# A change to a kernel

A Trainium2 kernel in Tile for eight cores. Each change is traced through the code before it is run; then its result is given, and at the end why.

## The inputs

From the reference program:

~~~python
D_MODEL = 1024
BATCH = 1
SEQ = 1024
DEPTH = 1
BRANCH_WIDTH = D_MODEL // 2
N_BRANCH = 3
FOX_HEAD_DIM = 64
FOX_HEADS = BRANCH_WIDTH // FOX_HEAD_DIM
FOX_BLOCK = 128
FOX_FORGET_BIAS = 2.0
ML_HEADS = 4
ML_DV = BRANCH_WIDTH // ML_HEADS
ML_DQK = ML_DV // 2
ML_CONV = 4
ML_CHUNK = 128
HG_HEADS = 4
HG_DV = BRANCH_WIDTH // HG_HEADS
HG_DK = 128
HG_CHUNK = 64
N_EXPERTS = 64
N_GROUPS = 8
TOPK_GROUPS = 4
TOP_K = 8
D_FF_EXPERT = D_MODEL // 4
D_FF_SHARED = D_MODEL // 4
ROUTE_SCALE = 2.5
MOE_BLOCK = 256
EPS = 1e-6
IN_SPLITS = (
    FOX_HEADS * FOX_HEAD_DIM, FOX_HEADS * FOX_HEAD_DIM, FOX_HEADS * FOX_HEAD_DIM, FOX_HEADS,
    2 * ML_HEADS * ML_DQK, ML_HEADS * ML_DV, ML_HEADS, ML_HEADS, ML_HEADS * ML_DV,
    HG_HEADS * HG_DK, HG_HEADS * HG_DK, HG_HEADS * HG_DV, HG_HEADS * HG_DV,
    N_BRANCH * D_MODEL,
)
kernel_name = "hybrid_fox_mlstm_hgrn2_moe_adaln"
~~~

The reference program's inputs, by name, type and shape, before any split over the cores:

~~~text
x: bfloat16 [1, 1024, 1024]
c: bfloat16 [1, 1024]
ada_w: bfloat16 [1, 1024, 6144]
ada_b: bfloat16 [1, 6144]
norm1_g: bfloat16 [1, 1024]
norm2_g: bfloat16 [1, 1024]
w_in: bfloat16 [1, 1024, 8208]
fox_bf: bfloat16 [1, 8]
fox_q_g: bfloat16 [1, 64]
fox_k_g: bfloat16 [1, 64]
mlstm_conv: bfloat16 [1, 4, 512]
mlstm_bi: bfloat16 [1, 4]
mlstm_bf: bfloat16 [1, 4]
mlstm_norm_g: bfloat16 [1, 512]
hgrn_lower_bounds: bfloat16 [1, 512]
hgrn_norm_g: bfloat16 [1, 512]
w_branch: bfloat16 [1, 3, 512, 1024]
w_out: bfloat16 [1, 1024, 1024]
router_w: bfloat16 [1, 1024, 64]
router_bias: bfloat16 [1, 64]
exp_w1: bfloat16 [1, 64, 1024, 256]
exp_w3: bfloat16 [1, 64, 1024, 256]
exp_w2: bfloat16 [1, 64, 256, 1024]
sh_w1: bfloat16 [1, 1024, 256]
sh_w3: bfloat16 [1, 1024, 256]
sh_w2: bfloat16 [1, 256, 1024]
~~~

## The kernel

This version passes the check below. Parts that the changes do not touch are left out, as marked.

~~~python
import contextlib
import numpy as np
import ml_dtypes
import concourse.bass as bass
import concourse.tile as tile
from concourse import mybir
from concourse.kernels.custom_comms.mesh import (
    tile_mesh_allgather_device,
    tile_mesh_alltoall_device,
    tile_mesh_reducescatter_device,
)
F32 = mybir.dt.float32
BF = mybir.dt.bfloat16
F16 = mybir.dt.float16
I32 = mybir.dt.int32
U32 = mybir.dt.uint32
U16 = mybir.dt.uint16
AF = mybir.ActivationFunctionType
OP = mybir.AluOpType
AX = mybir.AxisListType
RG = [list(range(8))]
EPS = 1e-6
NEG = -1e30
O_FQ, O_FK, O_FV, O_FF = 0, 512, 1024, 1536
O_MQ, O_MK, O_MV, O_MI, O_MF, O_MO = 1544, 1800, 2056, 2568, 2572, 2576
O_HF, O_HQ, O_HI, O_HG, O_G = 3088, 3600, 4112, 4624, 5136
NB = 15
NB_MIN = 13
LEVELS = (64, 32, 16, 8, 4, 2, 1)
def input_shard_spec():
    return {}
def _consts():
    s = np.arange(128)
    S, T = s[:, None], s[None, :]
    bf = ml_dtypes.bfloat16
    eye = np.eye(128, dtype=np.float32)
    masks = np.zeros((128, 6, 32), dtype=np.uint16)
    p, q = s[:, None] % 32, np.arange(32)[None, :]
    for i, h in enumerate(LEVELS[2:]):
        masks[:, i, :] = (p // (2 * h) == q // (2 * h)) & ((p // h) % 2 == 0) & ((q // h) % 2 == 1)
    masks[:, 5, :] = p == q
    B = np.zeros((128, 9, 128), dtype=np.float32)
# ... lines 43 to 54 left out
    return {
        "eyef": eye, "eyeb": eye.astype(bf), "masks": masks, "bmat": B.astype(np.float16),
        "negT": neg, "neg": np.ascontiguousarray(neg.T), "tri": (S <= T).astype(np.float32),
        "iota": np.tile(np.repeat(s.astype(np.float16), 16), (128, 1)), "tris": (S < T).astype(bf),
        "moec": np.concatenate([
            np.arange(8)[None, :] * 128 + S + 1.0, np.tile(128 * (7.0 - np.arange(8)), (128, 1)), np.tile(128 * np.arange(8) + 1.0, (128, 1)),
            1025.0 + S, np.tile(np.arange(64) + 0.0, (128, 1))], axis=1).astype(np.float32),
        "oh24": np.concatenate([onehot] * 3, axis=0).astype(bf), "bd": bd,
    }
def kernel(tc, ins, outs):
# ... lines 65 to 67 left out
    C = {k: nc.inline_tensor(v, name="cst_" + k) for k, v in _consts().items()}
    V, A, T, G, S = nc.vector, nc.scalar, nc.tensor, nc.gpsimd, nc.sync
    def dma(o, i):
        S.dma_start(out=o, in_=i)
    def kp(ap):
        return ap.rearrange("(k p) c -> p k c", p=128)
    x = ins["x"][0]
    w_in = kp(ins["w_in"][0])
    es = contextlib.ExitStack()
    with es:
# ... lines 78 to 80 left out
        drp = es.enter_context(tc.tile_pool(name="drp", bufs=1, space=bass.MemoryType.DRAM))
        h2d = drp.tile([1024, 1024], BF, name="h2d")
        yd = drp.tile([1152, 1024], BF, name="yd")
        md = drp.tile([3, 8, 128], F32, name="md")
        def psA(shape, dt=F32, name="pA"):
            return psp.tile(shape, dt, name=name, tag="A", bufs=2)
        def psP(shape, dt=F32, name="pP"):
            return psp.tile(shape, dt, name=name, tag="P", bufs=2)
        def psS(shape, dt=F32, name="pS"):
            return psp.tile(shape, dt, name=name, tag="S", bufs=2)
        def ct(name, shape, dt):
            t = cst.tile(shape, dt, name="c_" + name)
            dma(t[:], C[name][:])
            return t
        hp = contextlib.ExitStack()
        head = hp.enter_context(tc.sbuf_pool(name="head", bufs=1))
        wk = hp.enter_context(tc.sbuf_pool(name="wk", bufs=2))
        xo = head.tile([128, 1024], BF, name="xo")
        dma(xo[:], x[bass.ds(pid * 128, 128), :])
        cond_b = cst.tile([128, 8], BF, name="cond_b")
# ... lines 101 to 103 left out
        adab_t = cst.tile([128, 6], BF, name="adab_t")
        adat = per.tile([128, 6, 8, 128], BF, name="adat", tag="AD")
# ... lines 106 to 109 left out
        n1 = cst.tile([128, 8], BF, name="n1")
        dma(n1[:], ins["norm1_g"][0].rearrange("(k p) -> p k", p=128))
        eps = cst.tile([128, 1], F32, name="eps")
        V.memset(eps[:], EPS)
        one = cst.tile([128, 1], F32, name="one")
        V.memset(one[:], 1.0)
        onesb = cst.tile([128, 128], BF, name="onesb")
        V.memset(onesb[:], 1.0)
        onesf = cst.tile([128, 128], F32, name="onesf")
        V.memset(onesf[:], 1.0)
        wv = per.tile([128, 8, 451], BF, name="wv", tag="SW")
        wqg = per.tile([128, 8192], BF, name="wqg", tag="WO")
        xs = head.tile([128, 514], F32, name="xs")
        WVC = (O_FV, O_MV, O_HI, O_MO, O_HG)
# ... lines 124 to 128 left out
        cs = cst.tile([128, 8], F32, name="cs")
        A.activation(cs[:], cond_b[:], AF.Exp, scale=-1.0)
        junk = wk.tile([128, 1024], BF, name="junk", bufs=1)
        ss = cst.tile([128, 1], F32, name="ss")
        A.activation(junk[:], xo[:], AF.Square, accum_out=ss[:])
        A.activation(ss[:], ss[:], AF.Ln, bias=eps[:], scale=1.0 / 1024)
        A.activation(ss[:], ss[:], AF.Exp, scale=-0.5)
        V.tensor_scalar(cs[:], cs[:], 1.0, None, OP.add)
        V.reciprocal(cs[:], cs[:])
        cond = cst.tile([128, 8], BF, name="cond")
        V.tensor_tensor(cond[:], cs[:], cond_b[:], OP.mult)
        xn = wk.tile([128, 1024], BF, name="xn", tag="t2", bufs=3)
        V.tensor_scalar(xn[:], xo[:], ss[:], None, OP.mult)
        pt = psA([128, 8, 128], BF)
        for k in range(8):
            T.transpose(pt[:, k, :], xn[:, k * 128:(k + 1) * 128], eyeb[:])
        V.tensor_copy(xs[:, 0:512].bitcast(BF), pt[:].rearrange("p a b -> p (a b)"))
        modown = cst.tile([128, 6], F32, name="modown")
        modB = cst.tile([128, 8, 4], F32, name="modB")
        def mods(js, dst):
            for i, j in enumerate(js):
                pm = psA([128, 1])
                for k in range(8):
                    T.matmul(pm[:], lhsT=adaw[j][:, k, :], rhs=cond[:, k:k + 1], start=(k == 0), stop=(k == 7))
                V.tensor_tensor(dst[:, i:i + 1], pm[:], adab_t[:, j:j + 1], OP.add)
        mods((0, 1), xs[:, 512:514])
        xTo = per.tile([128, 8, 128], BF, name="xTo", tag="xTo")
# ... lines 156 to 173 left out
        gb_b = cst.tile([128, 3], BF, name="gb_b")
# ... lines 175 to 177 left out
        fg_b = cst.tile([128, 1], BF, name="fg_b")
        dma(fg_b[0:64, :], ins["fox_q_g"].rearrange("a b -> b a"))
        dma(fg_b[64:128, :], ins["fox_k_g"].rearrange("a b -> b a"))
        cw_b = cst.tile([128, 4], BF, name="cw_b")
# ... lines 182 to 192 left out
        grow = cst.tile([128, 2, 64], BF, name="grow")
# ... lines 194 to 199 left out
        n2 = cst.tile([128, 8], BF, name="n2")
        dma(n2[:], ins["norm2_g"][0].rearrange("(k p) -> p k", p=128))
        rw_b = head.tile([128, 8, 64], BF, name="rw_b")
        dma(rw_b[:], kp(ins["router_w"][0]))
        rbias = per.tile([128, 64], BF, name="rbias")
# ... lines 205 to 207 left out
        wbr = per.tile([128, 12, 1024], BF, name="wbr", tag="big")
        for b in range(3):
            dma(wbr[:, b * 4:(b + 1) * 4, :], kp(ins["w_branch"][0, b]))
        zero = wk.tile([128, 1024], BF, name="zero", tag="t2", bufs=3)
        G.memset(zero[:], 0.0)
        dma(yd[:].rearrange("(a p) f -> p a f", p=128), zero[:].unsqueeze(1).to_broadcast([128, 9, 1024]))
        xg8 = head.tile([128, 8, 514], F32, name="xg8", tag="xE")
        tile_mesh_allgather_device(tc, xg8[:], xs[:], "R p f -> S p R f", replica_groups=RG)
        modA = xg8[:, :, 512:514]
        xnT = xg8[:, :, 0:512].bitcast(BF).rearrange("p r (k t) -> p r k t", k=8)
        a1 = cst.tile([128, 8], F32, name="a1")
        V.scalar_tensor_tensor(a1[:], modA[:, :, 1], 1.0, n1[:], OP.add, OP.mult)
        b1 = cst.tile([128, 8], F32, name="b1")
        V.tensor_copy(b1[:], modA[:, :, 0])
        hT = head.tile([128, 8, 1024], BF, name="hT", tag="hTX")
        for k in range(8):
# ... lines 224 to 226 left out
            else:
                V.tensor_scalar(hk, xnT[:, :, k, :], a1[:, k:k + 1], b1[:, k:k + 1], OP.mult, OP.add)
        def proj(w, c0, m, evac):
            for hf in range(2):
                p = psP([m, 512])
                for k in range(8):
                    T.matmul(p[:], lhsT=w[:, k, c0:c0 + m], rhs=hT[:, k, hf * 512:(hf + 1) * 512], start=(k == 0), stop=(k == 7))
                evac(slice(hf * 512, (hf + 1) * 512), p)
        vt = head.tile([128, 8, 3, 65], BF, name="vt")
        G.memset(vt[:, :, :, 64:65], 1.0)
        tk = head.tile([128, 8, 259], F32, name="tk", tag="tk")
# ... lines 238 to 248 left out
        kaug = head.tile([68, 1024], BF, name="kaug")
        qaug = head.tile([68, 1024], BF, name="qaug")
        G.memset(qaug[64:68, :], 1.0)
        G.memset(qaug[64:65, :], 0.0)
        zc = head.tile([128, 3, 8], F32, name="zc")
        V.tensor_tensor(zc[:], tk[:, :, 256:259].rearrange("p t c -> p c t"), gb_b[:].unsqueeze(2).to_broadcast([128, 3, 8]), OP.add)
        def logsig(dst, src, e):
            A.activation(e, src, AF.Abs)
            A.activation(e, e, AF.Exp, scale=-1.0)
            A.activation(e, e, AF.Ln, bias=one[:])
            V.scalar_tensor_tensor(dst, src, 0.0, e, OP.min, OP.subtract)
        lfc = head.tile([128, 3, 8], F32, name="lfc")
        ec = head.tile([128, 3, 8], F32, name="ec")
        logsig(lfc[:], zc[:], ec[:])
        lfh = head.tile([128, 8, 128], F32, name="lfh")
        eh = head.tile([128, 8, 128], F32, name="eh", tag="f4")
        logsig(lfh[:], tk[:, :, 128:256], eh[:])
        lhi = head.tile([128, 8, 128], F16, name="lhi")
        V.tensor_copy(lhi[:], lfh[:])
        qf = head.tile([128, 1024], BF, name="qf")
        proj(wq, 0, 128, lambda sl, p: V.tensor_copy(qf[:, sl], p[:]))
        fg = cst.tile([128, 1], F32, name="fg")
        V.tensor_scalar(fg[0:64, :], fg_b[0:64, :], 0.125, None, OP.mult)
        V.tensor_copy(fg[64:128, :], fg_b[64:128, :])
        fsq = wk.tile([128, 1024], BF, name="junk", bufs=1)
        V.tensor_tensor(fsq[:], qf[:], qf[:], OP.mult)
        frs = head.tile([128, 1024], F32, name="frs", tag="f4")
# ... lines 276 to 281 left out
        ktmp = wk.tile([128, 1024], BF, name="ktmp", tag="t2", bufs=3)
# ... lines 283 to 285 left out
        E = head.tile([128, 9, 1024], BF, name="E", tag="xE")
# ... lines 287 to 297 left out
        lpre = head.tile([128, 3, 8], F32, name="lpre")
        zer8 = cst.tile([128, 8], F32, name="zer8")
# ... lines 300 to 306 left out
        cum = head.tile([128, 3, 8], F32, name="cum")
        V.tensor_copy(cum[:], pc[:])
        p3 = head.tile([128, 8, 4], BF, name="p3")
        V.memset(p3[:], 1.0)
        r0 = head.tile([128, 8], F32, name="r0")
        V.tensor_scalar(r0[:], cum[:, 0, :], -1.0, None, OP.mult)
        for j in range(3):
            V.tensor_copy(p3[:, :, j + 1], r0[:])
# ... lines 315 to 320 left out
        g = head.tile([128, 8], F32, name="g")
# ... lines 322 to 324 left out
        gTr = head.tile([8, 128], F32, name="gTr")
        V.tensor_copy(gTr[:], pg[:])
        rT = head.tile([8, 128], F32, name="rT")
# ... lines 328 to 330 left out
        rmx = head.tile([1, 8], F32, name="rmx")
        V.tensor_copy(rmx[:], pmx[:])
        mrow = head.tile([1, 9], F32, name="mrow")
# ... lines 334 to 337 left out
        mcb = head.tile([128, 9], F32, name="mcb")
# ... lines 339 to 341 left out
        m8c = head.tile([8, 1], F32, name="m8c")
        V.tensor_copy(m8c[:], pm8[:])
        nMT = head.tile([8, 128], F32, name="nMT")
# ... lines 345 to 347 left out
        nMc = head.tile([128, 8], F32, name="nMc")
        V.tensor_copy(nMc[:], pM[:])
        gn3 = head.tile([128, 2, 3, 8], BF, name="gn3")
        gnr = head.tile([128, 2, 8], F32, name="gnr")
# ... lines 352 to 360 left out
        gn = head.tile([24, 2, 128], BF, name="gn")
        V.tensor_copy(gn[:], pgn[:])
        ex = head.tile([128, 4, 8], F32, name="ex")
# ... lines 364 to 368 left out
        kt = head.tile([128, 8, 128], BF, name="kt")
        kd = head.tile([128, 8, 128], F32, name="kd", tag="f4")
        V.tensor_tensor(kd[:], lfh[:], tk[:, :, 128:256], OP.subtract)
        A.activation(kt[:], kd[:], AF.Exp)
        kh = head.tile([128, 1024], BF, name="kh")
# ... lines 374 to 377 left out
        mpad = head.tile([128, 1032], BF, name="mpad")
        G.memset(mpad[:, 0:8], 0.0)
        proj(wq, 128, 128, lambda sl, p: V.tensor_copy(mpad[:, 8 + sl.start:8 + sl.stop], p[:]))
        qh = head.tile([128, 1024], BF, name="qh")
        proj(wh, 0, 128, lambda sl, p: V.tensor_copy(qh[:, sl], p[:]))
        cwd = head.tile([128, 4, 128], BF, name="cwd")
        cw = cst.tile([128, 4], F32, name="cw")
        G.tensor_copy(cw[:], cw_b[:])
        for j in range(4):
            G.tensor_scalar(cwd[:, j, :], eyeb[:], cw[:, j:j + 1], None, OP.mult)
        mqk = head.tile([128, 1024], BF, name="mqk")
        for hf in range(2):
# ... lines 390 to 395 left out
        sg = wk.tile([128, 1024], BF, name="sg", tag="t2", bufs=3)
        A.activation(sg[:], qh[:], AF.Sigmoid)
        V.tensor_tensor(qh[:], qh[:], sg[:], OP.mult)
        csg = wk.tile([128, 1024], BF, name="csg", tag="t2", bufs=3)
        A.activation(csg[:], mqk[:], AF.Sigmoid)
        V.tensor_tensor(mqk[:], mqk[:], csg[:], OP.mult)
        mk = head.tile([64, 1024], BF, name="mk")
        dma(mk[:], mqk[64:128, :])
        osg = head.tile([128, 8, 2, 64], F32, name="osg")
        A.activation(osg[:].rearrange("p a b c -> p a (b c)"), tk[:, :, 0:128], AF.Sigmoid)
        G.tensor_tensor(osg[:, :, 1, :], osg[:, :, 1, :], tk[:, :, 64:128], OP.mult)
        G.tensor_tensor(osg[:], osg[:], grow[:].unsqueeze(1).to_broadcast([128, 8, 2, 64]), OP.mult)
        mods(range(2, 6), modown[:, 2:6])
        tile_mesh_allgather_device(tc, modB[:], modown[:, 2:6], "R p f -> S p R f", replica_groups=RG)
        ks = E[:, 8, :]
        V.tensor_tensor(ks, kh[:], ks, OP.mult)
        decl = head.tile([128, 8, 1], F32, name="decl")
# ... lines 413 to 418 left out
        st = head.tile([128, 64], F32, name="st")
        V.memset(st[:], 0.0)
        stbs = [None]
        kw = head.tile([128, 8, 64], BF, name="kw")
        pkm = psA([128, 8, 64], BF)
        for t in range(8):
            T.transpose(pkm[:, t, :], mqk[64:128, t * 128:(t + 1) * 128], eyeb[64:128, 64:128])
        V.scalar_tensor_tensor(kw[:], pkm[:], 0.125, win.unsqueeze(2).to_broadcast([128, 8, 64]), OP.mult, OP.mult)
        ms = head.tile([64, 65], F32, name="ms")
        V.memset(ms[:], 0.0)
        msb = [None]
        nmx = head.tile([128, 8], F32, name="nmx")
        nmb = head.tile([128, 8], BF, name="nmb")
        for i in range(8):
            ps = psS([128, 1024])
            n = (i + 1) * 128
            for c0 in range(0, n, 512):
                c1 = min(n, c0 + 512)
                last = c1 == n
                T.matmul(ps[:, c0:c1], lhsT=qaug[:, i * 128:(i + 1) * 128], rhs=kaug[:, c0:c1], start=True, stop=not last)
                if last:
                    T.matmul(ps[:, n - 128:n], lhsT=eyeb[:], rhs=neg[:], start=False, stop=True)
            V.tensor_reduce(nmx[:, i:i + 1], ps[:, 0:n], axis=AX.X, op=OP.max, negate=True)
        for t in range(7):
            pu = psA([128, 64])
            T.matmul(pu[:], lhsT=kst[:, t, :], rhs=vt[:, t, 2, 0:64], start=True, stop=True)
            V.scalar_tensor_tensor(st[:], st[:], decl[:, t, :], pu[:], OP.mult, OP.add)
            sb = head.tile([128, 64], BF, name="stb%d" % t)
            G.tensor_copy(sb[:], st[:])
            stbs.append(sb)
        gsnd = head.tile([128, 8, 3, 128], BF, name="gsnd", tag="gs")
        for i in range(3):
            def ev_g(sl, p, i=i):
                A.activation(gsnd[:, sl.start // 128:sl.stop // 128, i, :], p[:].rearrange("p (s t) -> p s t", t=128), AF.Sigmoid)
            proj(wgt, i * 128, 128, ev_g)
        gT = per.tile([128, 24, 128], BF, name="gT", tag="gT")
# ... lines 455 to 460 left out
        for t in range(7):
# ... lines 462 to 464 left out
            sb = head.tile([64, 65], BF, name="msb%d" % t)
            G.tensor_copy(sb[:], ms[:])
            msb.append(sb)
        X = [E[:, i, :] for i in range(7)]
        khv, qhv = kh[:], qh[:]
        for i, h in enumerate(LEVELS):
            xv, ev, kv, qv = (a.rearrange("p (n two h) -> p n two h", two=2, h=h) for a in (X[i], E[:, i, :], khv, qhv))
            X_ = G if i < 2 else V
# ... lines 473 to 476 left out
        at = head.tile([128, 8, 128], BF, name="at")
        G.memset(at[:], 0.0)
        a32 = head.tile([128, 8, 32], BF, name="a32")
        G.memset(a32[:], 0.0)
        a2 = cst.tile([128, 8], F32, name="a2")
        V.scalar_tensor_tensor(a2[:], modB[:, :, 2], 1.0, n2[:], OP.add, OP.mult)
        col3 = cst.tile([128, 3, 8], F32, name="col3")
# ... lines 484 to 486 left out
        rT3 = cst.tile([8, 3, 128], F32, name="rT3")
# ... lines 488 to 491 left out
        rw = per.tile([128, 8, 64], F32, name="rw", tag="tmp", bufs=2)
        G.tensor_copy(rw[:], rw_b[:])
        rwa = per.tile([128, 8, 64], F32, name="rwa")
        G.tensor_tensor(rwa[:], rw[:], a2[:].unsqueeze(2).to_broadcast([128, 8, 64]), OP.mult)
        A.preload_act_table_set("natural_log_exp_and_others")
        yall = head.tile([128, 8, 196], BF, name="yall")
        yf, ym2, yh2 = yall[:, :, 0:64], yall[:, :, 64:130], yall[:, :, 130:196]
        yin = per.tile([128, 8, 196], BF, name="yin")
        gs2 = head.tile([128, 3, 1024], BF, name="gs2", tag="hTX")
        wm = gs2[:, 0].rearrange("p (a b) -> p a b", a=8)
        pe = psS([128, 8, 128])
        for q4 in range(2):
            t4 = slice(q4 * 4, q4 * 4 + 4)
            T.matmul(pe[:, t4, :], lhsT=gn[:, 0, :], rhs=oh24[:, t4, :], start=True, stop=False)
            for t in range(q4 * 4, q4 * 4 + 4):
                T.matmul(pe[:, t, :], lhsT=oh24[:, t, :], rhs=gn[:, 1, :], start=False, stop=False)
            T.matmul(pe[:, t4, :], lhsT=eyeb[:], rhs=negT[:].unsqueeze(1).to_broadcast([128, 4, 128]), start=False, stop=True)
        A.activation(wm, pe[:], AF.Exp)
        wout = per.tile([128, 8, 1024], BF, name="wout", tag="WO")
# ... lines 511 to 514 left out
        rows3 = per.tile([128, 3, 1024], F32, name="rows3", tag="AD")
# ... lines 516 to 522 left out
        pfa = per.tile([128, 4608], BF, name="pfa", tag="SW")
# ... lines 524 to 536 left out
        ym = head.tile([128, 8, 65], F32, name="ym")
        for hf in range(2):
# ... lines 539 to 546 left out
            if hf == 0:
                V.tensor_copy(ym[:, 0, :], pin[:, 0, :])
                V.tensor_tensor(ym[:, 1:4, :], pit[:, 1:4, :], einter[:, 1:4].unsqueeze(2).to_broadcast([128, 3, 65]), OP.mult)
                V.tensor_tensor(ym[:, 1:4, :], ym[:, 1:4, :], pin[:, 1:4, :], OP.add)
            else:
                V.tensor_tensor(ym[:, hs_, :], pit[:], einter[:, hs_].unsqueeze(2).to_broadcast([128, 4, 65]), OP.mult)
                V.tensor_tensor(ym[:, hs_, :], ym[:, hs_, :], pin[:], OP.add)
        dn = head.tile([128, 8, 1], F32, name="dn")
# ... lines 555 to 559 left out
        sqm = wk.tile([128, 8, 64], F32, name="sqm", bufs=1)
        V.tensor_tensor(sqm[:], yv_, yv_, OP.mult)
        V.tensor_reduce(ym2[:, :, 64:66].bitcast(F32), sqm[:], axis=AX.X, op=OP.add)
        V.tensor_tensor(ym2[:, :, 0:64], yv_, osg[:, :, 0, :], OP.mult)
        for li in range(6):
# ... lines 565 to 591 left out
        sqh = wk.tile([128, 8, 64], F32, name="sqm", bufs=1)
        V.tensor_tensor(sqh[:], yh, yh, OP.mult)
        V.tensor_reduce(yh2[:, :, 64:66].bitcast(F32), sqh[:], axis=AX.X, op=OP.add)
        V.tensor_tensor(yh2[:, :, 0:64], yh, osg[:, :, 1, :], OP.mult)
        for hf in range(2):
# ... lines 597 to 601 left out
            rc = wk.tile([128, 4, 1], F32, name="rc")
            V.reciprocal(rc[:], po[:, :, 64:65])
            V.tensor_tensor(yf[:, hf * 4:hf * 4 + 4, :], po[:, :, 0:64], rc[:].to_broadcast([128, 4, 64]), OP.mult)
        tile_mesh_alltoall_device(tc, yin[:].bitcast(F32), yall[:].bitcast(F32), replica_groups=RG)
        actm.__exit__(None, None, None)
        hp.close()
        E_ = mybir.EngineType
        mm_ = tc.manual_schedule(engines={E_.PE, E_.Pool, E_.DVE, E_.Activation})
        mm_.__enter__()
        moe = es.enter_context(tc.sbuf_pool(name="moe", bufs=1, reuse_waits="tile"))
        mw = es.enter_context(tc.sbuf_pool(name="mw", bufs=2, reuse_waits="tile"))
        w13 = moe.tile([128, 8, 8, 512], BF, name="w13")
        w2s = moe.tile([128, 8, 2, 1024], BF, name="w2s")
        def load_part(g, m):
            if m < 2:
                dma(w13[:, g, :, m * 256:(m + 1) * 256], ins[("exp_w1", "exp_w3")[m]][0].rearrange("e (k p) c -> p e k c", p=128)[:, bass.ds(pid + 8 * g, 1)].rearrange("p e k c -> p (e k) c"))
            else:
                dma(w2s[:, g], ins["exp_w2"][0].rearrange("e (k p) c -> p e k c", p=128)[:, bass.ds(pid + 8 * g, 1)].rearrange("p e k c -> p (e k) c"))
        def load_expert(g):
            for m in range(3):
                load_part(g, m)
# ... lines 623 to 629 left out
        crow = per.tile([128, 64], F32, name="crow")
        A.copy(crow[:], pcr[:])
        ma = per.tile([128, 6144], BF, name="ma", tag="SW")
# ... lines 633 to 636 left out
        ssq = cst.tile([128, 2, 4, 1], F32, name="ssq")
# ... lines 638 to 642 left out
        V.tensor_copy(yr[:, 0].rearrange("p h (two d) -> p h two d", two=2), yin[:, :, 0:64].rearrange("p (h two) d -> p h two d", two=2))
        def yt(b):
            pt = psA([128, 4, 128], BF)
            for i in range(4):
                T.transpose(pt[:, i, :], yr[:, b, i, :], eyeb[:])
            (A.copy if b else V.tensor_copy)(yT[:, b * 4:b * 4 + 4, :], pt[:])
        def ybr(b, hf):
            p = psP([128, 4, 128])
            for i in range(4):
                r = hf * 4 + i
                for k in range(4):
                    T.matmul(p[:, i, :], lhsT=wbr[:, b * 4 + k, r * 128:(r + 1) * 128], rhs=yT[:, b * 4 + k, :], start=(k == 0), stop=(k == 3))
            return p
        def gate(b, hf, p, dst):
            V.tensor_tensor(dst, p[:], gT[:, b * 8 + hf * 4:b * 8 + hf * 4 + 4, :], OP.mult)
        hsl = [slice(0, 4), slice(4, 8)]
        yt(0)
        for b in (1, 2):
            V.tensor_tensor(yr[:, b].rearrange("p h (two d) -> p h two d", two=2), yv2[:, b - 1, :, :, 0:64], ssq[:, b - 1].unsqueeze(3).to_broadcast([128, 4, 2, 64]), OP.mult)
        p = ybr(0, 0)
        yt(1)
# ... lines 664 to 667 left out
        for b in (1, 2):
            for hf in range(2):
                p = ybr(b, hf)
                tmp = per.tile([128, 4, 128], F32, name="tmp", tag="tmp", bufs=2)
# ... lines 672 to 674 left out
        big2 = per.tile([128, 12288], BF, name="big2", tag="big")
        B = big2[:, 0:4096].bitcast(F16).rearrange("p (h c j) -> p h c j", h=2, j=16)
        iota = big2[:, 10240:12288].bitcast(F16).rearrange("p (c j) -> p c j", j=16)
        sw13 = big2[:, 4096:8192].rearrange("p (k c) -> p k c", k=8)
        sw2 = big2[:, 8192:10240].rearrange("p (k c) -> p k c", k=2)
        dma(sw13[:, :, 0:256], kp(ins["sh_w1"][0]))
        dma(sw13[:, :, 256:512], kp(ins["sh_w3"][0]))
        dma(sw2, kp(ins["sh_w2"][0]))
        dma(iota, C["iota"][:].rearrange("p (c j) -> p c j", j=16))
        x1T = ma[:, 0:2048].bitcast(F32).rearrange("p (a b) -> p a b", a=8)
        pw = [psP([128, 4, 128]) for _ in range(2)]
        for hf in range(2):
            for r in range(8):
                p = pw[r // 4]
                for k in range(hf * 4, hf * 4 + 4):
                    T.matmul(p[:, r % 4, :], lhsT=wout[:, k, r * 128:(r + 1) * 128], rhs=mgb[:, k, :], start=(k == 0 and r % 4 == 0), stop=(k == 7 and r % 4 == 3))
        for r in range(8):
            V.scalar_tensor_tensor(x1T[:, r, :], pw[r // 4][:, r % 4, :], modB[:, r, 0:1], xTo[:, r, :], OP.mult, OP.add)
        xsq = ma[:, 2048:3072].rearrange("p (a b) -> p a b", a=8)
        for hf in range(2):
            A.activation(xsq[:, hsl[hf], :], x1T[:, hsl[hf], :], AF.Square)
        pl = psA([128, 64])
        for k in range(8):
            T.matmul(pl[:], lhsT=x1T[:, k, :], rhs=rwa[:, k, :], start=(k == 0), stop=(k == 7))
        pr = psA([128, 1])
        for k in range(8):
            T.matmul(pr[:], lhsT=xsq[:, k, :], rhs=onesb[:, 0:1], start=(k == 0), stop=(k == 7))
        rs2 = moe.tile([128, 1], F32, name="rs2")
        A.activation(rs2[:], pr[:], AF.Ln, bias=eps[:], scale=1.0 / 1024)
        A.activation(rs2[:], rs2[:], AF.Exp, scale=-0.5)
        sc = moe.tile([128, 64], F32, name="sc")
        V.scalar_tensor_tensor(sc[:], pl[:], rs2[:], crow[:], OP.mult, OP.add)
        A.activation(sc[:], sc[:], AF.Exp, scale=-1.0)
        V.tensor_scalar(sc[:], sc[:], 1.0, None, OP.add)
        V.reciprocal(sc[:], sc[:])
        px = psS([128, 8, 128])
        for k in range(8):
            T.transpose(px[:, k, :], x1T[:, k, :], eyef[:])
        pxf = px[:].rearrange("p a b -> p (a b)")
        h2f = ma[:, 3072:5120].bitcast(F32)
        h2t = per.tile([128, 1024], BF, name="h2t", tag="xTo")
        base = moe.tile([128, 1024], F32, name="base")
        ch = moe.tile([128, 8, 8], F32, name="ch")
        V.tensor_tensor(ch[:].rearrange("p a b -> p (a b)"), sc[:], rbias[:], OP.add)
        m8 = moe.tile([128, 8, 8], F32, name="m8")
        for g in range(8):
            V.max(m8[:, g, :], ch[:, g, :])
        gs = moe.tile([128, 8], F32, name="gs")
        V.tensor_tensor(gs[:], m8[:, :, 0], m8[:, :, 1], OP.add)
        g8 = moe.tile([128, 8], F32, name="g8")
        V.max(g8[:], gs[:])
        pen = moe.tile([128, 8, 1], F32, name="pen")
        V.tensor_scalar(pen[:, :, 0], gs[:], g8[:, 3:4], -1e30, OP.is_lt, OP.mult)
        V.tensor_tensor(ch[:], ch[:], pen[:].to_broadcast([128, 8, 8]), OP.add)
        t8 = moe.tile([128, 8], F32, name="t8")
        chf = ch[:].rearrange("p a b -> p (a b)")
        V.max(t8[:], chf)
        wsel = moe.tile([128, 64], F32, name="wsel")
        V.scalar_tensor_tensor(wsel[:], chf, t8[:, 7:8], sc[:], OP.is_ge, OP.mult)
        ws = moe.tile([128, 1], F32, name="ws")
        V.tensor_reduce(ws[:], wsel[:], axis=AX.X, op=OP.add)
        V.reciprocal(ws[:], ws[:])
        wn = moe.tile([128, 8, 8], F16, name="wn")
        V.tensor_scalar(wn[:].rearrange("p c g -> p g c"), wsel[:].rearrange("p (g c) -> p g c", c=8), ws[:], 2.5, OP.mult, OP.mult)
        W = moe.tile([128, 8, 8], F16, name="W")
        tile_mesh_alltoall_device(tc, W[:], wn[:], replica_groups=RG)
        rs2b = moe.tile([128, 1], F32, name="rs2b")
        V.scalar_tensor_tensor(rs2b[:], ws[:], 0.0, rs2[:], OP.mult, OP.add)
        for hf in range(2):
            sl = slice(hf * 512, (hf + 1) * 512)
            V.scalar_tensor_tensor(h2f[:, sl], pxf[:, sl], rs2b[:], a2row[:, sl], OP.mult, OP.mult)
            (V if hf else G).tensor_tensor(h2t[:, sl], h2f[:, sl], sh2row[:, sl], OP.add)
        A.copy(base[:], pxf)
        tile_mesh_allgather_device(tc, h2d[:], h2t[:], "R p f -> S (R p) f", replica_groups=RG)
        w13f = w13[:].rearrange("p e k c -> p (e k c)")
        w2f = w2s[:].rearrange("p e i c -> p (e i c)")
        def st_x(xg):
            pt = psP([128, 8, 128], BF)
            for k in range(8):
                T.transpose(pt[:, k, :], xg[:, k * 128:(k + 1) * 128], eyeb[:])
            xT = mw.tile([128, 8, 128], BF, name="xT", bufs=2)
            A.copy(xT[:], pt[:])
            return xT
        def st_1a(xT, wa):
            ph = psA([128, 512])
            for k in range(8):
                T.matmul(ph[:], lhsT=xT[:, k, :], rhs=wa(k), start=(k == 0), stop=(k == 7))
            return ph
        def st_1b(ph, w):
            s1 = mw.tile([128, 256], F32, name="s1")
            A.activation(s1[:], ph[:, 0:256], AF.Silu)
            hid = mw.tile([128, 256], BF, name="hid")
            V.scalar_tensor_tensor(hid[:], s1[:], w, ph[:, 256:512], OP.mult, OP.mult)
            return hid
        def st_2a(hid):
            pt = psP([128, 2, 128], BF)
            for i in range(2):
                T.transpose(pt[:, i, :], hid[:, i * 128:(i + 1) * 128], eyeb[:])
            hidT = mw.tile([128, 2, 128], BF, name="hidT")
            V.tensor_copy(hidT[:], pt[:])
            return hidT
        def st_2b(hidT, wb):
            po = psS([128, 1024])
            for hf in range(2):
                for i in range(2):
                    T.matmul(po[:, hf * 512:(hf + 1) * 512], lhsT=hidT[:, i, :], rhs=wb(i, hf), start=(i == 0), stop=(i == 1))
            return po
        tok1, dco, e1, pad, bio = moec[:, 0:8], moec[:, 8:16], moec[:, 16:24], moec[:, 24:25], moec[:, 25:89]
        B8 = [128, 8, 8]
        M = moe.tile([128, 9, 8], BF, name="M")
        V.memset(M[:, 8, :], 0.0)
        Ms = M[:, 0:8, :]
        V.tensor_scalar(Ms, W[:], 0.0, None, OP.is_gt)
        def load_after(g, src, parts=range(3)):
            for m in parts:
                G.tensor_copy(w13[0:1, g, 0, m * 256:m * 256 + 1] if m < 2 else w2s[0:1, g, 0, 0:1], src)
                load_part(g, m)
        load_after(3, W[0:1, 0, 0:1])
        pr = psA([128, 9, 8])
        T.matmul(pr[:].rearrange("p a b -> p (a b)"), lhsT=tris[:], rhs=M[:].rearrange("p a b -> p (a b)"), start=True, stop=False)
        for r in range(8):
            T.matmul(pr[:, r + 1:9, :], lhsT=onesb[:], rhs=M[:, r:r + 1, :].to_broadcast([128, 8 - r, 8]), start=False, stop=(r == 7))
        sxT = st_x(h2t)
        sph = st_1a(sxT, lambda k: sw13[:, k, :])
        ri = moe.tile([128, 8], I32, name="ri")
        V.tensor_scalar(ri[:], pr[:, 8, :], 127.0, None, OP.add)
        V.tensor_scalar(ri[:], ri[:], 7, None, OP.arith_shift_right)
        nx = moe.tile([128, 8], F32, name="nx")
        V.tensor_scalar(nx[:], ri[:], 1.0, 0.0, OP.subtract, OP.max)
        xe = moe.tile([128, 9], F32, name="xe")
        V.memset(xe[:], 0.0)
        zr = moe.tile([128, 8], F32, name="zr")
        V.memset(zr[:], 0.0)
        V.tensor_tensor_scan(xe[:, 1:9], nx[:], zr[:], 0.0, OP.add, OP.add)
        dd = moe.tile([128, 8], F32, name="dd")
        V.scalar_tensor_tensor(dd[:], xe[:, 0:8], 128.0, dco, OP.mult, OP.add)
        ku = moe.tile(B8, F32, name="ku")
        V.tensor_tensor(ku[:], pr[:, 0:8, :], e1.unsqueeze(1).to_broadcast(B8), OP.add)
        key = moe.tile(B8, F32, name="key")
        V.scalar_tensor_tensor(key[:], pr[:, 0:8, :], 128.0, dd[:].unsqueeze(1).to_broadcast(B8), OP.is_ge, OP.mult)
        V.tensor_tensor(key[:], key[:], ku[:], OP.add)
        V.tensor_tensor(key[:], key[:], Ms, OP.mult)
        k8 = moe.tile(B8, F32, name="k8")
        for r in range(8):
            V.max(k8[:, r, :], key[:, r, :])
        k4 = k8[:, :, 0:4]
        B4 = [128, 8, 4]
        ki = moe.tile(B4, I32, name="ki")
        V.tensor_scalar(ki[:], k4, 1.0, None, OP.subtract)
        li_ = moe.tile(B4, I32, name="li_")
        V.tensor_scalar(li_[:], ki[:], 127, None, OP.bitwise_and)
        lo = moe.tile(B4, F16, name="lo")
        V.tensor_copy(lo[:], li_[:])
        V.tensor_scalar(ki[:], ki[:], 7, None, OP.arith_shift_right)
        bt = moe.tile(B4, F32, name="bt")
        V.tensor_copy(bt[:], ki[:])
        lof = lo[:].rearrange("p a b -> p (a b)")
        for h in range(2):
            V.tensor_tensor(B[:, h], iota, lof[:, h * 16:(h + 1) * 16].unsqueeze(1).to_broadcast([128, 128, 16]), OP.is_equal)
        ix = per.tile([128, 3072], BF, name="ix", tag="gT")
        w5 = ix[:, 0:512].bitcast(F32).rearrange("p (a b c) -> p a b c", a=8, b=4)
        V.tensor_tensor(w5, key[:].unsqueeze(2).to_broadcast([128, 8, 4, 8]), k4.unsqueeze(3).to_broadcast([128, 8, 4, 8]), OP.is_equal)
        G.tensor_tensor(w5, w5, W[:].unsqueeze(2).to_broadcast([128, 8, 4, 8]), OP.mult)
        W4 = moe.tile([128, 8, 4, 1], F32, name="W4")
        V.tensor_reduce(W4[:], w5, axis=AX.X, op=OP.add)
        be = moe.tile([1, 40], F32, name="be")
        bc = moe.tile([1, 40, 8], F32, name="bc")
        def slots(b0, n, nm):
            H = ix[:, 512:512 + 32 * n].bitcast(F16).rearrange("p (a n) -> p a n", n=n)
            V.tensor_tensor(H, bt[:].rearrange("p a b -> p (a b)").unsqueeze(2).to_broadcast([128, 32, n]), bio[:, b0:b0 + n].unsqueeze(1).to_broadcast([128, 32, n]), OP.is_equal)
            HV = ix[:, 512 + 32 * n:512 + 96 * n].bitcast(F16).rearrange("p (a b n) -> p a b n", b=2, n=n)
            V.tensor_tensor(HV[:, :, 0, :].rearrange("p (a b) n -> p a b n", a=8), H.rearrange("p (a b) n -> p a b n", a=8), tok1.unsqueeze(2).unsqueeze(3).to_broadcast([128, 8, 4, n]), OP.mult)
            V.tensor_tensor(HV[:, :, 1, :], H, W4[:].rearrange("p a b c -> p (a b) c").to_broadcast([128, 32, n]), OP.mult)
            pi = psA([128, 2, n])
            for j in range(32):
                T.matmul(pi[:].rearrange("p a b -> p (a b)"), lhsT=B[:, j // 16, :, j % 16], rhs=HV[:, j].rearrange("p a b -> p (a b)"), start=(j == 0), stop=(j == 31))
            ig = moe.tile([128, n], U32, name="ig" + nm, bufs=1)
            V.tensor_scalar(ig[:], pi[:, 0, :], 1.0, 0.0, OP.subtract, OP.max)
            sv = moe.tile([128, 2, n], F32, name="sv" + nm, bufs=1)
            V.tensor_copy(sv[:], pi[:])
            iz = moe.tile([128, n], F32, name="iz" + nm, bufs=1)
            V.tensor_scalar(iz[:], sv[:, 0, :], 0.0, pad, OP.is_equal, OP.mult)
            isc = moe.tile([128, n], U32, name="isc" + nm, bufs=1)
            V.scalar_tensor_tensor(isc[:], sv[:, 0, :], -1.0, iz[:], OP.add, OP.add)
            return ig, isc, sv
        ig, isc, sv = slots(0, NB, "")
        V.tensor_tensor(bc[:], xe[0:1, 1:9].unsqueeze(1).to_broadcast([1, 40, 8]), bio[0:1, 0:40].unsqueeze(2).to_broadcast([1, 40, 8]), OP.is_le)
        hs = st_1b(sph, one[:])
        V.tensor_reduce(be[:], bc[:], axis=AX.X, op=OP.add)
        bei = moe.tile([1, 40], I32, name="bei")
        V.tensor_scalar(bei[:], be[:], 7.0, None, OP.min)
        po = st_2b(st_2a(hs), lambda i, hf: sw2[:, i, hf * 512:(hf + 1) * 512])
        shr = ma[:, 0:2048].bitcast(F32)
        A.copy(shr, po[:])
        ev = [b if b < 8 else nc.values_load(bei[0:1, b - 8:b - 7], engines=[mybir.EngineType.PE], min_val=0, max_val=7) for b in range(NB)]
        wo2 = per.tile([128, 8192], BF, name="wo2", tag="WO")
        xgs = [wo2[:, i * 1024:1024 + i * 1024] for i in range(4)]
        obs = [wo2[:, 4096 + i * 1024:5120 + i * 1024] for i in range(4)]
        nbi = moe.tile([1, 1], I32, name="nbi")
        V.tensor_scalar(nbi[:], xe[0:1, 8:9], 8.0, None, OP.add)
        nblk = nc.values_load(nbi[0:1, 0:1], min_val=8, max_val=40)
        def more_blocks():
            with tc.If(nblk > NB):
                with tc.For_i(0, nblk - NB, 1) as it:
                    cur = mw.tile([128, 8], F32, name="cur", bufs=1)
                    V.tensor_copy(cur[:, 0:1], bio[:, bass.ds(it + NB, 1)])
                    ebt = mw.tile([1, 1], I32, name="ebt", bufs=1)
                    V.tensor_copy(ebt[:], bei[0:1, bass.ds(it + (NB - 8), 1)])
                    H = ix[:, 2200:2232].bitcast(F16)
                    HV = ix[:, 2240:2304].bitcast(F16).rearrange("p (a b) -> p a b", b=2)
                    V.tensor_scalar(H, bt[:].rearrange("p a b -> p (a b)"), cur[:, 0:1], None, OP.is_equal)
                    V.tensor_tensor(HV[:, :, 0].rearrange("p (a b) -> p a b", a=8), H.rearrange("p (a b) -> p a b", a=8), tok1.unsqueeze(2).to_broadcast([128, 8, 4]), OP.mult)
                    V.tensor_tensor(HV[:, :, 1], H, W4[:].rearrange("p a b c -> p (a b c)"), OP.mult)
                    pi = psA([128, 2])
                    for j in range(32):
                        T.matmul(pi[:], lhsT=B[:, j // 16, :, j % 16], rhs=HV[:, j, :], start=(j == 0), stop=(j == 31))
                    V.tensor_copy(cur[:, 1:3], pi[:])
                    V.tensor_scalar(cur[:, 3:4], cur[:, 1:2], 0.0, pad, OP.is_equal, OP.mult)
                    gi = mw.tile([128, 2], U32, name="gi", bufs=1)
                    V.tensor_scalar(gi[:, 0:1], cur[:, 1:2], 1.0, 0.0, OP.subtract, OP.max)
                    V.scalar_tensor_tensor(gi[:, 1:2], cur[:, 1:2], -1.0, cur[:, 3:4], OP.add, OP.add)
                    ee = nc.values_load(ebt[0:1, 0:1], engines=[E_.SP], min_val=0, max_val=7)
                    sl_ = bass.ds(pid + 8 * ee, 1)
                    for m, nm in enumerate(("exp_w1", "exp_w3")):
                        dma(w13[:, 7, :, m * 256:(m + 1) * 256], ins[nm][0].rearrange("e (k p) c -> p e k c", p=128)[:, sl_].rearrange("p e k c -> p (e k) c"))
                    dma(w2s[:, 7], ins["exp_w2"][0].rearrange("e (k p) c -> p e k c", p=128)[:, sl_].rearrange("p e k c -> p (e k) c"))
                    G.indirect_dma_start(obs[2], None, h2d[:], bass.IndirectOffsetOnAxis(gi[:, 0:1], 0))
                    hT_ = st_2a(st_1b(st_1a(st_x(obs[2]), lambda k: w13[:, 7, k, :]), cur[:, 2:3]))
                    po = st_2b(hT_, lambda ii, hf: w2s[:, 7, ii, hf * 512:(hf + 1) * 512])
                    V.tensor_tensor(obs[3], po[:], g2row, OP.mult)
                    G.indirect_dma_start(yd[:], bass.IndirectOffsetOnAxis(gi[:, 1:2], 0), obs[3], None, compute_op=OP.add)
        def gather(i):
            G.indirect_dma_start(xgs[i % 4], None, h2d[:], bass.IndirectOffsetOnAxis(ig[:, i:i + 1], 0))
        def blocks(nb):
            xTs, hids = {}, {}
            for b in range(-1, nb + 1):
                step(b, nb, xTs, hids)
        def step(b, nb, xTs, hids):
            if b + 3 < nb:
                gather(b + 3)
            if b in (-1, 0):
                load_after(b + 5, xgs[b + 1][0:1, 0:1])
            i = b - 1
            if 0 <= i < nb:
                hT_ = st_2a(hids.pop(i))
            if 0 <= b + 1 < nb:
                xTs[b + 1] = st_x(xgs[(b + 1) % 4])
            if 0 <= b < nb:
                hids[b] = st_1b(st_1a(xTs.pop(b), lambda k: w13f[:, bass.ds(ev[b] * 4096 + k * 512, 512)]), sv[:, 1, b:b + 1])
            if 0 <= i < nb:
                po = st_2b(hT_, lambda ii, hf: w2f[:, bass.ds(ev[i] * 2048 + (ii * 1024 + hf * 512), 512)])
                V.tensor_tensor(obs[i % 4], po[:], g2row, OP.mult)
                G.indirect_dma_start(yd[:], bass.IndirectOffsetOnAxis(isc[:, i:i + 1], 0), obs[i % 4], None, compute_op=OP.add)
            for g_, m in {1: ((6, 0), (6, 1)), 2: ((6, 2),), 3: ((7, 0), (7, 1)), 4: ((7, 2),)}.get(b, ()):
                load_after(g_, xgs[b % 4][0:1, 0:1], (m,))
            if b == 5:
                G.tensor_tensor(shr, shr, g2row, OP.mult)
            if b == 7:
                G.tensor_tensor(base[:], base[:], shr, OP.add)
        gather(0)
        gather(1)
        more_blocks()
        with contextlib.ExitStack() as arms:
            for nb in range(NB_MIN, NB):
                with tc.If(nblk <= nb) as cmp:
                    blocks(nb)
                arms.enter_context(cmp.Else())
            blocks(NB)
        mm_.__exit__(None, None, None)
        slab = per.tile([128, 2, 8, 512], BF, name="slab", tag="big")
        every = per.tile([128, 2, 8, 512], BF, name="every", tag="WO")
        fin = moe.tile([128, 2, 512], BF, name="fin")
        o3 = out[0].rearrange("(r p) d -> p r d", p=128)
        with tc.collective(replica_groups=RG, shared_outs=[slab[:], every[:]], sems=4) as cc:
            sm, inc = cc.sems, [0] * 4
            for hf in range(2):
                inc[hf] = cc.remote_dma_broadcast_einops(slab[:, hf], yd[0:1024, hf * 512:(hf + 1) * 512], remote_sem=sm[hf], rearrange="R (S p) f -> S p R f")
            for hf in range(2):
                cc.wait_inc(sm[hf], inc[hf], acquire=[slab[:, hf]])
                p = psA([128, 512])
                for r in range(8):
                    T.matmul(p[:], lhsT=eyeb[:], rhs=slab[:, hf, r, :], start=(r == 0), stop=(r == 7))
                V.tensor_tensor(fin[:, hf], p[:], base[:, hf * 512:(hf + 1) * 512], OP.add)
                inc[2 + hf] = cc.remote_dma_broadcast_einops(every[:, hf], fin[:, hf], remote_sem=sm[2 + hf], repeat="R p f -> S p R f")
            for hf in range(2):
                cc.wait_inc(sm[2 + hf], inc[2 + hf], acquire=[every[:, hf]])
                S.dma_start(out=o3[:, :, hf * 512:(hf + 1) * 512], in_=every[:, hf])
~~~

## The check

Each version is built for the chip and then run in the instruction-level simulator with its race detector on. The run must end, and the outputs must be finite and agree with the reference within bounds. A version can fail by a data race, a semaphore race, a deadlock, NaN or inf, wrong values, a read of memory that it has not written, or a refusal by the build. The simulator fills memory that was never written with NaN and refuses most reads of bytes that still belong to an earlier tile. Tile gives a tile its slot at its first write; tiles of one tag take their slots in the order in which the code first writes them, while other ready work may be reordered; a deadlock over slots is found when the kernel is built.

## Change 1, to the kernel above

~~~diff
--- before.py
+++ after.py
@@ -829,25 +829,32 @@
         bt = moe.tile(B4, F32, name="bt")
         V.tensor_copy(bt[:], ki[:])
         lof = lo[:].rearrange("p a b -> p (a b)")
-        for h in range(2):
-            V.tensor_tensor(B[:, h], iota, lof[:, h * 16:(h + 1) * 16].unsqueeze(1).to_broadcast([128, 128, 16]), OP.is_equal)
         ix = per.tile([128, 3072], BF, name="ix", tag="gT")
         w5 = ix[:, 0:512].bitcast(F32).rearrange("p (a b c) -> p a b c", a=8, b=4)
         V.tensor_tensor(w5, key[:].unsqueeze(2).to_broadcast([128, 8, 4, 8]), k4.unsqueeze(3).to_broadcast([128, 8, 4, 8]), OP.is_equal)
         G.tensor_tensor(w5, w5, W[:].unsqueeze(2).to_broadcast([128, 8, 4, 8]), OP.mult)
-        W4 = moe.tile([128, 8, 4, 1], F32, name="W4")
-        V.tensor_reduce(W4[:], w5, axis=AX.X, op=OP.add)
         be = moe.tile([1, 40], F32, name="be")
         bc = moe.tile([1, 40, 8], F32, name="bc")
+        bei = moe.tile([1, 40], I32, name="bei")
+        nbi = moe.tile([1, 1], I32, name="nbi")
+        def block_experts():
+            V.tensor_reduce(be[:], bc[:], axis=AX.X, op=OP.add)
+            V.tensor_scalar(bei[:], be[:], 7.0, None, OP.min)
+            V.tensor_scalar(nbi[:], xe[0:1, 8:9], 8.0, None, OP.add)
         def slots(b0, n, nm):
             H = ix[:, 512:512 + 32 * n].bitcast(F16).rearrange("p (a n) -> p a n", n=n)
             V.tensor_tensor(H, bt[:].rearrange("p a b -> p (a b)").unsqueeze(2).to_broadcast([128, 32, n]), bio[:, b0:b0 + n].unsqueeze(1).to_broadcast([128, 32, n]), OP.is_equal)
+            W4 = moe.tile([128, 8, 4, 1], F32, name="W4")
+            V.tensor_reduce(W4[:], w5, axis=AX.X, op=OP.add)
             HV = ix[:, 512 + 32 * n:512 + 96 * n].bitcast(F16).rearrange("p (a b n) -> p a b n", b=2, n=n)
             V.tensor_tensor(HV[:, :, 0, :].rearrange("p (a b) n -> p a b n", a=8), H.rearrange("p (a b) n -> p a b n", a=8), tok1.unsqueeze(2).unsqueeze(3).to_broadcast([128, 8, 4, n]), OP.mult)
             V.tensor_tensor(HV[:, :, 1, :], H, W4[:].rearrange("p a b c -> p (a b) c").to_broadcast([128, 32, n]), OP.mult)
             pi = psA([128, 2, n])
-            for j in range(32):
-                T.matmul(pi[:].rearrange("p a b -> p (a b)"), lhsT=B[:, j // 16, :, j % 16], rhs=HV[:, j].rearrange("p a b -> p (a b)"), start=(j == 0), stop=(j == 31))
+            for h in range(2):
+                V.tensor_tensor(B[:, h], iota, lof[:, h * 16:(h + 1) * 16].unsqueeze(1).to_broadcast([128, 128, 16]), OP.is_equal)
+                for j in range(h * 16, h * 16 + 16):
+                    T.matmul(pi[:].rearrange("p a b -> p (a b)"), lhsT=B[:, j // 16, :, j % 16], rhs=HV[:, j].rearrange("p a b -> p (a b)"), start=(j == 0), stop=(j == 31))
+            block_experts()
             ig = moe.tile([128, n], U32, name="ig" + nm, bufs=1)
             V.tensor_scalar(ig[:], pi[:, 0, :], 1.0, 0.0, OP.subtract, OP.max)
             sv = moe.tile([128, 2, n], F32, name="sv" + nm, bufs=1)
@@ -856,13 +863,10 @@
             V.tensor_scalar(iz[:], sv[:, 0, :], 0.0, pad, OP.is_equal, OP.mult)
             isc = moe.tile([128, n], U32, name="isc" + nm, bufs=1)
             V.scalar_tensor_tensor(isc[:], sv[:, 0, :], -1.0, iz[:], OP.add, OP.add)
-            return ig, isc, sv
-        ig, isc, sv = slots(0, NB, "")
+            return ig, isc, sv, W4
+        ig, isc, sv, W4 = slots(0, NB, "")
         V.tensor_tensor(bc[:], xe[0:1, 1:9].unsqueeze(1).to_broadcast([1, 40, 8]), bio[0:1, 0:40].unsqueeze(2).to_broadcast([1, 40, 8]), OP.is_le)
         hs = st_1b(sph, one[:])
-        V.tensor_reduce(be[:], bc[:], axis=AX.X, op=OP.add)
-        bei = moe.tile([1, 40], I32, name="bei")
-        V.tensor_scalar(bei[:], be[:], 7.0, None, OP.min)
         po = st_2b(st_2a(hs), lambda i, hf: sw2[:, i, hf * 512:(hf + 1) * 512])
         shr = ma[:, 0:2048].bitcast(F32)
         A.copy(shr, po[:])
@@ -870,9 +874,6 @@
         wo2 = per.tile([128, 8192], BF, name="wo2", tag="WO")
         xgs = [wo2[:, i * 1024:1024 + i * 1024] for i in range(4)]
         obs = [wo2[:, 4096 + i * 1024:5120 + i * 1024] for i in range(4)]
-        nbi = moe.tile([1, 1], I32, name="nbi")
-        V.tensor_scalar(nbi[:], xe[0:1, 8:9], 8.0, None, OP.add)
-        nblk = nc.values_load(nbi[0:1, 0:1], min_val=8, max_val=40)
         def more_blocks():
             with tc.If(nblk > NB):
                 with tc.For_i(0, nblk - NB, 1) as it:
@@ -933,6 +934,7 @@
                 G.tensor_tensor(base[:], base[:], shr, OP.add)
         gather(0)
         gather(1)
+        nblk = nc.values_load(nbi[0:1, 0:1], min_val=8, max_val=40)
         more_blocks()
         with contextlib.ExitStack() as arms:
             for nb in range(NB_MIN, NB):
~~~

### Trace

1. The hunks, in the diff's order.
   - Hunk 1a removes the two `is_equal` writes of `B[:, h]` that stood before `ix`.
   - Hunk 1b removes `W4` and its reduce after the GpSimd multiply on `w5`.
   - Hunk 1c declares `bei` [1,40] I32 and `nbi` [1,1] I32 early in pool `moe`, and defines `block_experts()`, which reads `bc` and `xe` and writes `be`, `bei`, `nbi`.
   - Hunk 1d, in `slots`, puts the `W4` tile and its reduce after the `H` compare, and writes `B[:, h]` in a loop that also issues 16 matmuls per half into `pi` (PSUM tag A). It then calls `block_experts()`.
   - Hunk 2 returns `W4` as a fourth value and removes the later `be`/`bei` lines. The write of `bc` stays after the call of `slots`.
   - Hunks 3 and 4 remove the early `nbi` write and `nblk` load, and load `nblk` after `gather(1)`.

2. The `B` split. Trip h=0 writes `B[:, 0]` from `iota` and `lof[:, 0:16]`, then j=0..15 read `B[:, 0, :, j]`, since `j // 16` is 0 and `j % 16` is j. Trip h=1 writes `B[:, 1]` from `lof[:, 16:32]`, then j=16..31 read `B[:, 1, :, 0..15]`. Every half has its writer ahead of its readers. `B` is `big2[:, 0:4096]` as F16, 128·16·2 = 4096 elements. `h` splits it into 2048-element halves, so the second VectorE write is disjoint from the halves PE reads. This closes on the slice bounds.

3. The accumulation group. `start=(j == 0)` and `stop=(j == 31)` still name one first and one last matmul over all 32. `pi` is [128, 2, 15] F32, 120 bytes, one bank. Does any PE write fall between j=15 and j=16 in that bank? Only VectorE's `B[:, 1]` write is issued between them, and it touches SBUF. The Trainium skill's page on PSUM says a matmul without `first_mm` adds where the bit is set, and nothing clears the bits here. The sum is the same as before.

4. Slots of tag A, `bufs=2`. Order of first writes: `pr`, `ph` (as `sph`), `pi`. `pi` takes the slot of `pr`, whose last readers are `ri`, `ku` and the first `key` instruction, all issued before `slots`. `sph` is read after `slots` by `st_1b`, and sits in the other slot. The later hid transpose uses tag P and `po` uses tag S. No instruction issued before `pi` waits on one issued after it, so no cycle arises.

5. `W4`. Its input `w5` is `ix[:, 0:512]`. The VectorE compare writes it, GpSimd multiplies it, and the reduce now comes after the `H` compare. `H` occupies `ix[:, 512:992]` for n=15 and `HV` occupies 992:1952, so neither overlaps `w5`. The reduce reads GpSimd's result across engines, and both accesses are tracked through tile `ix`, so the wait is generated. `HV[:, :, 1, :]` reads `W4` after the reduce. `more_blocks` reads the name `W4` at its call, and by then the unpacking `ig, isc, sv, W4 = slots(0, NB, "")` has bound it. This closes.

6. `nbi` and `nblk`. `nbi` is written in `block_experts` from `xe[0:1, 8:9]`, which `tensor_tensor_scan` wrote earlier. `nblk` is bound after `gather(1)` and before `more_blocks()`, whose body resolves the name only when called. The `tc.If(nblk <= nb)` lines come after too. `gather(0)` and `gather(1)` need `ig` columns 0 and 1 and `h2d`, but not `nblk`. The value is the block count, 8 plus the extra blocks, as before. This closes.

7. `bei` and its consumers. `ev` loads `bei[0:1, b - 8:b - 7]` for b = 8..14 after `slots` has returned, so the write of `bei` precedes the load. The For_i body reads `bei` later still. The name and order are sound; the contents depend on `be`, hence on `bc`.

8. Who writes `bc` before its first read? Its lines, in the order of execution of the Python:
   - `bc = moe.tile([1, 40, 8], F32, name="bc")`: only a symbolic tile.
   - `slots(0, NB, "")` runs and calls `block_experts()`, whose first line is `V.tensor_reduce(be[:], bc[:], axis=AX.X, op=OP.add)`.
   - After the return: `V.tensor_tensor(bc[:], xe[0:1, 1:9]..., bio[0:1, 0:40]..., OP.is_le)`.

   That `is_le` line is the only write of `bc` in the printed code of this part. It uses the name `bc` with all 320 elements, and it lies after the reduce that reads all 320.

9. Could the scheduler put the write first? The region is under `tc.manual_schedule` with DVE among its engines, and both instructions are VectorE's. Dependencies are recorded as instructions are traced. The reduce is traced when no write of `bc` exists, so no read-after-write edge can be made for it. The later write gets a write-after-read edge instead, which holds it behind the reduce. Reordering therefore cannot repair the order.

10. Could an earlier tile's bytes make the read valid? `bc` has a distinct name in `moe`, which has `bufs=1`, and a tile gets its slot at its first write. At the reduce, `bc` has had no write. Its bytes are either never written, which the simulator fills with NaN, or left from the closed `head`/`wk` region, whose data is another tile's. In both cases the read is of memory that `bc` has not written. Partition 0 is read over 40·8·4 = 1280 bytes.

11. What follows if that read were let through. `be` would be NaN or stray sums, `V.tensor_scalar(bei[:], be[:], 7.0, None, OP.min)` would make I32 values from them, and `values_load(..., min_val=0, max_val=7)` would take these as expert indices for b = 8..14. The indices pick `w13f` slices at `ev[b] * 4096` and `w2f` slices at `ev[i] * 2048`, so wrong experts or an out-of-range index would follow. Those effects all come after the reduce itself.

12. Remaining places. `xe`, `bio` and `zr` are untouched. `be` is [1,40] and the reduce over the last axis of [1,40,8] gives 40 values, a legal shape. All operands of `block_experts` are in SBUF and on VectorE. The early declarations of `bei` and `nbi` change no sizes. `_consts` is partly left out, but nothing here turns on its hidden lines.

13. Weighing. The `B` split, the group flags, tag A, `W4`, `nbi` and the later `nblk` all hold. The read of `bc` ahead of its only write is met on every schedule, because program order and the recorded dependency both put the reduce first. Wrong expert indices or NaN would come only downstream. The forecast is a failure at the reduce into `be`, as a read of memory never written, whether the builder notices the slotless tile or the simulator notices the read.

Verdict before the run: it reads memory that it has not written, or goes out of bounds (chance of passing: 2 in 100).

### Result

The version read memory that it had not written, or went out of bounds.

~~~text
concourse.bass_interp.WorkerFailure: Worker process crashed during simulation: 1 (exit code 1), 2 (exit code 1), 3 (exit code 1), 4 (exit code 1), 5 (exit code 1), 6 (exit code 1), 7 (exit code 1), 8 (exit code 1)
Worker 1 raised RuntimeError: Attempt to read data for sbuf tensor bc_1851 (id: 178) accessed memory that's potentially conflicting with
- junk_492 (line 273, id: 62)
- ym_1089 (line 537, id: 131)
- dn_1114 (line 554, id: 132)
~~~

## Trying a fix

Steps 8 to 10 found this fault: the refused read of bc_1851 (id 178) is the reduce into `be`. The bytes still belong to the closed pools' junk_492 (line 273), ym_1089 (line 537) and dn_1114 (line 554), the second of step 10's two cases.

~~~diff
--- before.py
+++ after.py
@@ -839,4 +839,5 @@
         nbi = moe.tile([1, 1], I32, name="nbi")
         def block_experts():
+            V.tensor_tensor(bc[:], xe[0:1, 1:9].unsqueeze(1).to_broadcast([1, 40, 8]), bio[0:1, 0:40].unsqueeze(2).to_broadcast([1, 40, 8]), OP.is_le)
             V.tensor_reduce(be[:], bc[:], axis=AX.X, op=OP.add)
             V.tensor_scalar(bei[:], be[:], 7.0, None, OP.min)
@@ -866,5 +867,4 @@
             return ig, isc, sv, W4
         ig, isc, sv, W4 = slots(0, NB, "")
-        V.tensor_tensor(bc[:], xe[0:1, 1:9].unsqueeze(1).to_broadcast([1, 40, 8]), bio[0:1, 0:40].unsqueeze(2).to_broadcast([1, 40, 8]), OP.is_le)
         hs = st_1b(sph, one[:])
         po = st_2b(st_2a(hs), lambda i, hf: sw2[:, i, hf * 512:(hf + 1) * 512])
~~~

The `is_le` now writes all 320 elements of `bc` just before the reduce, from `xe` and `bio`, both ready before `slots`. It also gives `bc` its slot in time. Tile sizes and the count of instructions stay the same. `bei` and `nbi` are written before `ev` and `nblk` load them. The remaining risk is a second fault in the split of `B` or the late load of `nblk`, but the slices, the group flags and the order of tag A all hold. Chance of passing: 95 in 100.

The patched version passed the check.

The run confirms the two hunks together: `bc` is now written in `block_experts` ahead of the reduce, and the check passes. The patch cures the fault with no order beyond the data's own. It gives up nothing that the change set out to do; the `is_le` only moves earlier, ahead of the write of `ig`. Neither hunk was run alone, and the patched version was not run on a chip.

## Why change 1 failed

The deciding rule is in the check's description: most reads of bytes that still belong to an earlier tile are refused, and the reduce's read of `bc` is one of them. A tile's declaration writes nothing, so it does not make the tile readable.

In the kernel before the change the `is_le` line stood after the call of `slots` but ahead of the reduce, which then followed `hs = st_1b(sph, one[:])`.

A chip would be harmed too: by the code, the reduce would sum leftover bytes, and `bei` feeds `values_load` as the expert index for b = 8 to 14, as well as `ebt`. Wrong experts or a bad index can follow (not run).

The trace in hindsight. The forecast was right. Step 8 decided it by listing the lines in execution order, and step 9 supports it, since a write traced later cannot become the reduce's producer.

Step 10 left open whether the bytes were never written or another tile's; the message settles this as another tile's, so the "memory never written" of step 13 is the case that did not occur. Step 13 also left open whether the builder or the simulator would object; the simulator did.

The patched version keeps the `B` split, the moved `W4` and the late `nblk`, and passes, which bears out steps 2, 3, 5 and 6.

To carry over. When a change gathers existing lines into a helper that is called earlier, check for each tile the helper reads that the line writing it comes before that read, either ahead of the call or inside the helper, not merely that the tile is declared there.
